# A change to a kernel

A Trainium2 kernel in raw Bass. Each change is traced through the code before it is run; then its result is given, and at the end why.

## The inputs

From the reference program:

~~~python
D_MODEL = 2048
BATCH = 1
SEQ = 256
DEPTH = 1
N_META = 16
EPS = 1e-6
HG_HEADS = 8
HG_KDIM = 128
HG_VDIM = 128
HG_WIDTH_K = HG_HEADS * HG_KDIM
HG_WIDTH_V = HG_HEADS * HG_VDIM
HG_CHUNK = 64
AT_HEADS = 8
AT_HDIM = 128
AT_WIDTH = AT_HEADS * AT_HDIM
IDX_HEADS = 16
IDX_HDIM = 64
IDX_TOPK_MAX = 256
Q_BLOCK = 128
D_FF = 5632
CONV_W = 3
IN_SIZES = (HG_WIDTH_K, HG_WIDTH_K, HG_WIDTH_V, HG_WIDTH_V,
            AT_WIDTH, AT_WIDTH, AT_WIDTH,
            IDX_HEADS * IDX_HDIM, IDX_HDIM, IDX_HEADS,
            D_MODEL, D_MODEL)
D_IN = sum(IN_SIZES)
kernel_name = "hgrn2_dsa_gated_hybrid_block"
_drawn_inputs = setup_inputs
def setup_inputs(seed: int = 0) -> dict:
    key = jax.random.key(seed)
    ks = jax.random.split(key, 20)
    nrm = jax.random.normal
    f32 = jnp.float32
    def gain(k, shape):
        return 1.0 + 0.02 * nrm(k, shape, f32)
    return {
        "x": nrm(ks[0], (BATCH, SEQ, D_MODEL), f32),
        "meta_tokens": nrm(ks[1], (N_META, D_MODEL), f32),
        "attn_norm_w": gain(ks[2], (DEPTH, D_MODEL)),
        "w_in": nrm(ks[3], (DEPTH, D_MODEL, D_IN), f32) * D_MODEL ** -0.5,
        "hgrn_lb_logits": 0.5 * nrm(ks[4], (DEPTH + 1, HG_WIDTH_K), f32),
        "hgrn_norm_w": gain(ks[5], (DEPTH, HG_VDIM)),
        "idx_k_norm_w": gain(ks[6], (DEPTH, IDX_HDIM)),
        "w_branch_hgrn": nrm(ks[7], (DEPTH, HG_WIDTH_V, D_MODEL), f32) * HG_WIDTH_V ** -0.5,
        "w_branch_dsa": nrm(ks[8], (DEPTH, AT_WIDTH, D_MODEL), f32) * AT_WIDTH ** -0.5,
        "w_out": nrm(ks[9], (DEPTH, D_MODEL, D_MODEL), f32) * D_MODEL ** -0.5,
        "ffn_norm_w": gain(ks[10], (DEPTH, D_MODEL)),
        "w_ffn_gate": nrm(ks[11], (DEPTH, D_MODEL, D_FF), f32) * D_MODEL ** -0.5,
        "w_ffn_up": nrm(ks[12], (DEPTH, D_MODEL, D_FF), f32) * D_MODEL ** -0.5,
        "ffn_conv_w": nrm(ks[13], (DEPTH, CONV_W, D_FF), f32) * CONV_W ** -0.5,
        "ffn_conv_b": 0.01 * nrm(ks[14], (DEPTH, D_FF), f32),
        "w_ffn_down": nrm(ks[15], (DEPTH, D_FF, D_MODEL), f32) * D_FF ** -0.5,
        "final_norm_w": gain(ks[16], (D_MODEL,)),
    }
def setup_inputs(seed=0):
    import zlib
    import numpy as np
    out = dict(_drawn_inputs(seed))
    spreads = {}
    factors = {'attn_norm_w': 2.87,
     'hgrn_lb_logits': 2.773,
     'hgrn_norm_w': 6.902,
     'idx_k_norm_w': 3.861,
     'ffn_norm_w': 3.937,
     'ffn_conv_b': 28.5,
     'final_norm_w': 8.42}
    for name, (base, spread) in spreads.items():
        noise = np.random.default_rng([zlib.crc32(name.encode()), seed]).standard_normal(out[name].shape)
        drawn = base * np.exp(spread * noise) if base else spread * noise
        out[name] = __import__('jax').numpy.asarray(drawn.astype(out[name].dtype))
    for name, factor in factors.items():
        out[name] = (out[name] * factor).astype(out[name].dtype)
    return out
~~~

## The kernel

This version passes the check below. Parts that the changes do not touch are left out, as marked.

~~~python
from contextlib import ExitStack
import concourse.bass as bass
from concourse import mybir
F32 = mybir.dt.float32
F32R = mybir.dt.float32r
ACT = mybir.ActivationFunctionType
ALU = mybir.AluOpType
AX = mybir.AxisListType
ds = bass.ds
P = 128
D = 2048
KT = D // P
META, SEQ = 16, 256
T = META + SEQ
T0 = META - 2
TQ = T - T0
HEADS = 8
# ... lines 18 to 20 left out
CH = 16
# ... lines 22 to 24 left out
SCALE = float(P) ** -0.5
BIG = 2.0 ** 100
# ... lines 27 to 51 left out
END = META + P
ZB = HEADS * T * 4
class Steps:
    def __init__(self, sem):
        self.sem, self.base, self.per, self.i, self.j = sem, 0, 0, None, 0
    def enter(self, i, per):
        self.base, self.i, self.per, self.j = self.base + self.j, i, per, 0
    def leave(self, times):
        assert self.j == self.per, (self.j, self.per)
        self.base, self.i, self.j = self.base + self.per * times, None, 0
    def value(self):
        return self.base + self.j if self.i is None else self.i * self.per + (self.base + self.j)
    def link(self, eng, ins):
        ins.then_inc(self.sem, 1)
        self.j += 1
        eng.wait_ge(self.sem, self.value())
def hybrid_block(nc, x, meta_tokens, attn_norm_w, w_in, hgrn_lb_logits, hgrn_norm_w, idx_k_norm_w,
# ... lines 69 to 71 left out
    with ctx:
# ... lines 73 to 75 left out
        def at(name, offset, shape, dt=F32):
            size = 4
            for n in shape[1:]:
                size *= n
            assert offset + size <= SLAB, (name, offset + size)
            return nc.alloc_sbuf_tensor_at(name, shape, dt, offset=ORIGIN + offset, align_bytes=8)
# ... lines 82 to 92 left out
        R = [133120 + ZB * j for j in range(9)]
        m_hi = at("m_hi", R[0], [P, KT, TQ], F32R)
        m_lo = at("m_lo", R[0] + 16512, [P, KT, TQ], F32R)
        BIAS = R[8] + 64
        STG = R[8] + 2304
        CON = STG + 4112
# ... lines 99 to 103 left out
        u_meta = at("u_meta", R[4] + 7680, [P, KT, META])
# ... lines 105 to 116 left out
        relu = [at(f"relu{a}", R[7] + 2176 * a, [P, END + T]) for a in range(2)]
# ... lines 118 to 122 left out
        k_meta = at("k_meta", R[5] + 8192, [P, HEADS, CH])
# ... lines 124 to 129 left out
        z_att = at("z_att", R[4], [P, 24, T])
        iq_st = [at(f"iq_st{a}", STG + 1024 * a, [P, SEQ]) for a in range(2)]
        gate_st = [at(f"gate_st{a}", R[3] + 6144 + 1032 * a, [P, TQ]) for a in range(2)]
        qkv_st = at("qkv_st", STG, [P, 3, T])
        probs = at("probs", R[7], [P, 2, T])
        v_keys = at("v_keys", R[7] + 2176, [P, 3, P])
# ... lines 136 to 142 stand in the diff
        z_g = at("z_g", R[3], [P, HEADS, TQ])
        o_sq = at("o_sq", R[0], [P, HEADS, TQ])
        o_rs = at("o_rs", R[1], [P, HEADS, TQ])
        yh_hi = at("yh_hi", UA, [P, HEADS, TQ], F32R)
# ... lines 147 to 150 left out
        x_sh = [at(f"x_sh{a}", (BIAS, R[4])[a], [P, 4, SEQ]) for a in range(2)]
        xt = [at(f"xt{a}", BIAS + 4096 + 1024 * a, [P, SEQ]) for a in range(2)]
# ... lines 153 to 158 left out
        g_raw = [at(f"g_raw{a}", BIAS + 1032 * a, [P, TQ]) for a in range(2)]
# ... lines 160 to 162 left out
        h_tok = [at(f"h_tok{c}", HRES + 8256 * c, [P, 2, D // 2]) for c in range(2)]
        fin_row = at("fin_row", UA, [P, D])
        f_scr = [at(f"f_scr{a}", UA + 8192 + 2048 * a, [P, 512]) for a in range(2)]
        f_acc = at("f_acc", R[7] + 7232, [P, 2, 4])
# ... lines 167 to 173 stand in the diff
        vec_b = at("vec_b", CON + 1536, [P, V_B])
        vec_c = at("vec_c", CON + 1888, [P, V_C])
        eps = at("eps", CON + 2144, [P, 1])
        spare = at("spare", CON + 2152, [P, 6])
# ... lines 178 to 180 left out
        pairs_meta = at("pairs_meta", CON + 2464, [P, HEADS, 2, CH])
        ps = [ctx.enter_context(nc.psum_tensor(f"ps{i}", [P, 512], F32)) for i in range(8)]
        gate_spill = nc.dram_tensor("gate_spill", (P, 2 * KT, TQ), F32).ap()
        h_spill = nc.dram_tensor("h_spill", (SEQ, D), F32).ap()
        def sem(name):
            return ctx.enter_context(nc.semaphore(name))
# ... lines 187 to 202 left out
        consts = sem("consts")
# ... lines 204 to 267 left out
        v_turned = sem("v_turned")
        logits = sem("logits")
        v_copied = sem("v_copied")
        max_ready = sem("max_ready")
# ... lines 272 to 277 stand in the diff
        ya_ready = sem("ya_ready")
        o_sq_ready = sem("o_sq_ready")
        o_sum = sem("o_sum")
        o_std = sem("o_std")
# ... lines 282 to 320 left out
        pool_step = sem("pool_step")
# ... lines 322 to 354 left out
        def _(sp):
# ... lines 356 to 358 left out
            sp.dma_start(x_tok[0][P - META:P, :], meta_tokens).then_inc(x_in[0], 16)
# ... lines 360 to 368 left out
            def columns(first, count, source, c0):
                with sp.Fori(0, count // 2) as i:
                    for b in range(2):
                        load(2 * i + (first + b), (first + b) % 2, source[:, :, ds(512 * i + (c0 + 256 * b), 256)])
# ... lines 373 to 392 left out
            with sp.Fori(0, 4) as i:
                for b in range(2):
                    p = U_MERGE // 2 + b
                    sp.wait_ge(lo_ready, 4 * i + (2 * p - 2))
                    for branch, src in ((0, bh_cols), (1, bd_cols)):
                        sp.dma_start(raw_b[p % 2][:, branch, :, :], src[:, :, ds(512 * i + 256 * b, 256)])\
                          .then_inc(landed[p % 2], 16)
            columns(U_OUT // 2, 8, wo_cols, 0)
            for half, (u_ff, u_down) in enumerate(((U_FF, U_DOWN), (U_FF2, U_DOWN2))):
                with sp.Fori(0, FH // 2) as i:
                    for b, src in ((0, wg_cols), (1, wu_cols)):
                        load(2 * i + (u_ff // 2 + b), (u_ff // 2 + b) % 2,
                             src[:, :, ds(256 * i + half * FH * P, 256)])
                for j in range(0, FH, 2):
# ... lines 407 to 413 left out
                    if half == 1 and j == 4:
                        sp.wait_ge(projected, u_down)
                        sp.dma_start(fin_row[:], final_norm_w.rearrange("(a n) -> a n", a=1).to_broadcast([P, D]))\
# ... lines 417 to 419 left out
                    sp.wait_ge(done[t], c + 1)
                    sp.dma_start(out[0, P * t:P * t + P, 1024 * c:1024 * c + 1024], h_tok[c][:, t, :])\
                      .then_inc(stored, 16)
            sp.wait_ge(stored, 4 * 16)
# ... lines 424 to 439 stand in the diff
            for j in range(2):
                pool.wait_ge(z_free, U_IQ + j + 3)
                pool.tensor_copy(iq_st[j][:], iq[:, j, 2:TQ]).then_inc(iq_staged, 1)
            pool.wait_ge(z_free, U_QFI + 2)
            with pool.Fori(1, 4) as i:
                for j in range(2):
                    pool.wait_ge(scored, 4 * i + (2 * j - 2))
                    pool.tensor_copy(iq_st[j][:], iq[:, ds(2 * i + j, 1), 2:TQ].rearrange("p a t -> p (a t)"))\
                        .then_inc(iq_staged, 1)
            pool.wait_ge(score_added, IDXH + 2)
            for t in range(2):
                w = END + P * t
                pool.affine_select(out=score[t][:, 0:w], in_=score[t][:, 0:w], compare_op=ALU.is_ge, fill=FUTURE,
                                   base=META + P * t, pattern=[[-1, w]], channel_multiplier=1)\
                    .then_inc(score_masked, 1)
            for t in range(2):
                pool.wait_ge(chosen, t + 1)
                w = END + P * t
                pool.affine_select(out=bias[:, t, 0:w], in_=bias[:, t, 0:w], compare_op=ALU.is_ge, fill=-BIG,
                                   base=META + P * t, pattern=[[-1, w]], channel_multiplier=1)\
                    .then_inc(bias_ready, 1)
            def keep_where(tile, pattern, base, cm, last=False):
                ins = pool.affine_select(out=tile, in_=tile, compare_op=ALU.is_ge, fill=0.0, base=base,
                                         pattern=pattern, channel_multiplier=cm)
                if last:
                    ins.then_inc(masks_made, 1)
                else:
                    steps.link(pool, ins)
            steps.link(pool, pool.memset(masks[:], 1.0))
            steps.link(pool, pool.memset(anti[:], 0.0))
            pool.affine_select(out=anti[:], in_=anti[:], compare_op=ALU.not_equal, fill=1.0, base=1 - P,
                               pattern=[[1, P]], channel_multiplier=1).then_inc(masks_made, 1)
# ... lines 472 to 484 left out
            def stage_head(h):
                for n, t0 in enumerate((T0, 0, 0)):
                    pool.tensor_copy(qkv_st[:, n, t0:T], z_att[:, ds(h + 8 * n, 1), t0:T].rearrange("p a t -> p (a t)"))\
# ... lines 488 to 495 left out
            with pool.Fori(1, 8) as h:
                pool.wait_ge(logits, h)
# ... lines 498 to 523 left out
            def squares(n, tile, last=False):
                pool.wait_ge(out_free, n + 3)
                src = h_res[:, tile, :].rearrange("p a t -> p (a t)")
                ins = pool.tensor_tensor(h_sq[:], src, src, ALU.mult)
# ... lines 528 to 539 left out
            for a in range(4):
                pool.dma_start(xm_sh[32 * a:32 * a + 2, :, :], meta_blocks[a, T0:META, :, :]).then_inc(xm_in, 16)
            pool.wait_ge(projected, U_OUT)
            x_quad(1)
            for n in range(16):
# ... lines 545 to 547 left out
                if n == 15:
                    pool.tensor_copy(spare[:, 5:6], ssq[:, 0:1]).then_inc(ssq_ready, 1)
# ... lines 550 to 559 left out
        def _(pe):
            mm = nc.tensor.matmul
# ... lines 562 to 580 left out
            pe.wait_ge(consts, 4)
            warm_up(3)
            pe.wait_ge(norm_in, 16)
            nc.tensor.transpose(ps[6][:, 0:KT], vec_rows[0:KT, 0, :], ident[0:KT, 0:KT]).then_inc(norm_turned, 1)
# ... lines 585 to 642 left out
            def spread_roots():
                pe.wait_ge(x_diag, 3)
                mm(ps[2][:, 0:T], ones[:], diag[:, P - META:3 * P], start=True, stop=True).then_inc(x_spread, 1)
# ... lines 646 to 662 left out
            products(ps[0][:, 0:TQ], 2, range(8, KT), *tokens(T0)).then_inc(projected, 1)
# ... lines 664 to 756 left out
            def meta_outputs(g):
# ... lines 758 to 760 left out
                for j in range(4):
                    rows = slice(32 * j, 32 * j + CH)
                    mm(ps[2 + j][:, 0:TQ], v_meta[rows, g, :], intra_meta[rows, g, :], start=True, stop=False,
                       skip_group_check=True)
            def outputs(h):
                pe.wait_ge(hv_copied, h + 1)
                o, part = ps[2 + h % 4], intra[h // 4]
                mm(o[:, 2:TQ], v_tok[h % 2][:, 0, :], part[:, h % 4, 0::2, :], start=False, stop=False,
                   skip_group_check=True)
                mm(o[:, 2 + P:TQ], v_tok[h % 2][:, 1, :], part[:, h % 4, 1, :], start=False, stop=True,
# ... lines 771 to 794 left out
            for u in range(32):
# ... lines 796 to 798 left out
                with_jobs(U_GATE + u, T0, gate_jobs(u))
            def o_squares(h):
# ... lines 801 to 803 left out
                mm(ps[2 + h % 2][:, 0:TQ], ones[:], o_sq[:, h, :], start=True, stop=True).then_inc(o_sum, 1)
            def head_logits(h):
                pe.wait_ge(qkv_staged, 3 * (h + 1))
                for m, (a, b) in enumerate(((0, P), (P, 2 * P), (2 * P, T))):
# ... lines 808 to 820 stand in the diff
                if u < 2:
                    pe.wait_ge(gates_free, 32 + u + 1)
                pe.wait_ge(z_free, n - 32 + 1)
                with_jobs(n, T0 if u < 8 else 0, attention_jobs(u))
            for i in range(2):
                for u in range(4):
                    def turn_p(i=i, u=u):
                        pe.wait_ge(p_ready, 4 * i + (u + 1))
                        pe.wait_ge(v_copied, 8 * i + 2 * (u + 1))
                        for t in range(2):
# ... lines 831 to 838 stand in the diff
                        pe.wait_ge(ya_ready, 4 * i + (u + 1))
                        mm(ps[2][:, 0:TQ], v_keys[:, 0, :], p_first, start=True, stop=False, skip_group_check=True)
                        mm(ps[2][:, TQ - END:TQ], v_keys[:, 1, :], p_next, start=False, stop=False,
                           skip_group_check=True)
                        mm(ps[2][:, TQ - CH:TQ], v_keys[:, 2, :], p_last, start=False, stop=True,
# ... lines 844 to 846 left out
                    project(4 * i + n, n % 4, n % 2, T0, ((0, 13), (13, KT)), (turn_p, values))
                    if 4 * i + u < HEADS - 1:
                        head_logits(4 * i + u + 1)
# ... lines 850 to 896 left out
            for half, (u_ff, u_down) in enumerate(((U_FF, U_DOWN), (U_FF2, U_DOWN2))):
# ... lines 898 to 902 left out
                if half == 0:
# ... lines 904 to 909 left out
                    mm(ps[4][:, 0:TQ], ones[:], h_sq[:], start=False, stop=True).then_inc(ssq_sum, 1)
# ... lines 911 to 955 left out
        def _(act):
            activation = nc.scalar.activation
            def settle():
                act.wait_ge(consts, 4)
# ... lines 960 to 994 left out
            act.wait_ge(consts, 4)
            activation(spare[:, 0:1], eps[:], ACT.Sqrt).then_inc(gates_free, 2)
            activation(spare[:, 1:2], eps[:], ACT.Copy).then_inc(relu_done, 4)
# ... lines 998 to 1000 left out
            activation(junk[:], x_tok[0][:], ACT.Square, accum_out=rstat[:, 0:1]).then_inc(x_sum, 1)
# ... lines 1002 to 1013 left out
            activation(u_hi[:, :, 0:META], u_meta[:], ACT.Copy).then_inc(meta_rounded, 1)
# ... lines 1015 to 1023 left out
            activation(w_hi[2][:, 0:8, :], raw[1][:, 0:8, 0:P], ACT.Copy).then_inc(hi_half, 1)
            act.wait_ge(landed[1], landed_by[1])
            activation(w_hi[2][:, 8:KT, :], raw[1][:, 8:KT, 0:P], ACT.Copy).then_inc(hi_ready, 1)
            round_unit(3, 3, landed_by[1])
            activation(junk[:], x_tok[1][:], ACT.Square, accum_out=rstat[:, 1:2]).then_inc(x_sum, 1)
            act.wait_ge(x_sum, 3)
            activation(rstat[:, 3:6], rstat[:, 0:3], ACT.Sqrt, bias=eps[:], scale=1.0 / D).then_inc(x_std, 1)
# ... lines 1031 to 1034 left out
            activation(lb[:, 1:3, :], lb[:, 1:3, :], ACT.Exp).then_inc(lb_exp, 1)
            ahead(2)
            act.wait_ge(key_sum, 1)
            activation(k_rs[:], ps[2][:, 0:T], ACT.Sqrt, bias=eps[:], scale=1.0 / 64).then_inc(key_std, 1)
            for n in range(3, 10):
                ahead(n)
            def score_unit(i, u, split):
                act.wait_ge(scored, 4 * i + (u + 1))
                act.wait_ge(score_added, 4 * i + (u + 1))
                activation(relu[u % 2][:], ps[2 + u][:, 0:END + T], ACT.Relu).then_inc(relu_done, 1)
                split()
            loop(U_QFI, 4, 4, score_unit)
            for u in range(8):
# ... lines 1048 to 1053 left out
                if u == 2:
                    activation(z_q[:, :, T0:T], z_q[:, :, T0:T], ACT.Silu).then_inc(sig_ready, 1)
                if u == 5:
                    act.wait_ge(sig_ready, 3)
                    for h in range(HEADS):
                        activation(logs[:, h, :], sig[:, h, :], ACT.Ln, scale=lb[:, 3, h:h + 1],
                                   bias=lb[:, 1, h:h + 1]).then_inc(log_ready, 1)
            def level_decays(level):
                m, x = 1 << level, xs[level % 2]
                act.wait_ge(span_ready, 2 * level + 2)
                activation(x[:, 0, :, :], x[:, 0, :, :], ACT.Exp).then_inc(decay_ready, 1)
# ... lines 1065 to 1068 left out
                else:
                    act.wait_ge(summed, level)
                    src, dst = logs[:, :, END:T], x[:, 1, :, :]
                activation(dst, src, ACT.Exp).then_inc(decay_ready, 1)
            def copy_v(h):
# ... lines 1074 to 1076 left out
                activation(v_tok[h % 2][:], ps[6 + h % 2][:, 0:2 * P].rearrange("p (a b) -> p a b", a=2),
                           ACT.Copy).then_inc(hv_copied, 1)
            def take_o(h):
                act.wait_ge(o_made, h + 1)
                activation(z_v[:, h, T0:T], ps[2 + h % 4][:, 0:TQ], ACT.Copy).then_inc(o_out, 1)
            act.wait_ge(forget_ready, HEADS)
            for u in range(32):
# ... lines 1084 to 1087 left out
                if u == 10:
                    act.wait_ge(meta_span, 3)
                    activation(k_meta[:], k_meta[:], ACT.Exp).then_inc(meta_decay, 1)
                    activation(pairs_meta[:, :, 0, 0:CH - 1], pairs_meta[:, :, 0, 0:CH - 1], ACT.Exp)\
                        .then_inc(meta_decay, 1)
                    activation(pairs_meta[:, :, 1, :], pairs_meta[:, :, 1, :], ACT.Exp).then_inc(meta_decay, 1)
                if u == 16:
                    act.wait_ge(gram_done, LEVELS)
                    for g in range(2):
                        activation(intra[g][:, :, 2, :], ps[4 + g][:].rearrange("p (h t) -> p h t", h=4), ACT.Copy)\
                            .then_inc(top_taken, 1)
                    act.wait_ge(summed, LEVELS)
                    activation(xq_all[:], logs[:, :, META:T], ACT.Exp).then_inc(all_decay, 1)
                if u == 19:
                    act.wait_ge(meta_done, 1)
                    for g in range(2):
                        activation(intra_meta[:, g, 2:TQ], ps[2 + g][:, 0:SEQ], ACT.Copy).then_inc(meta_taken, 1)
                if u == 20:
                    act.wait_ge(pm_done, 1)
                    activation(intra_meta[:, :, 0:2], ps[6][:, 0:4].rearrange("p (g t) -> p g t", t=2), ACT.Copy)\
                        .then_inc(meta_taken, 1)
                    act.wait_ge(vm_done, 1)
                    activation(v_meta[:], ps[7][:, 0:2 * P].rearrange("p (g c) -> p g c", g=2), ACT.Copy)\
# ... lines 1111 to 1117 left out
                act.wait_ge(projected, n + 1)
                activation(gate_st[b][:], ps[n % 2][:, 0:TQ], ACT.Copy).then_inc(gates_free, 1)
                act.wait_ge(gates_free, u + 3)
                act.dma_start(gate_spill[:, u, :], gate_st[b][:]).then_inc(spilled[b], 16)
# ... lines 1122 to 1127 stand in the diff
                if u % 3 == 2:
                    act.wait_ge(o_sum, h + 1)
                    activation(o_rs[:, h, :], ps[2 + h % 2][:, 0:TQ], ACT.Sqrt, bias=eps[:], scale=1.0 / P)\
                        .then_inc(o_std, 1)
            def head_unit(i, u, split):
                h1 = 4 * i + (u + 1)
                act.wait_ge(v_turned, h1)
                activation(v_keys[:, 0:2, :], ps[6][:, 0:2 * P].rearrange("p (a b) -> p a b", a=2), ACT.Copy)\
                    .then_inc(v_copied, 1)
                activation(v_keys[0:CH, 2, :], ps[6][0:CH, 2 * P:3 * P], ACT.Copy).then_inc(v_copied, 1)
                act.wait_ge(max_ready, h1)
# ... lines 1139 to 1149 stand in the diff
                act.wait_ge(pv_done, h1)
# ... lines 1151 to 1156 stand in the diff
                if h < HEADS:
                    activation(z_g[:, h, :], z_g[:, h, :], ACT.Silu).then_inc(g_ready, 1)
                if h:
                    act.wait_ge(o_gated, h)
                    activation(yh_hi[:, h - 1, :], z_v[:, h - 1, T0:T], ACT.Copy).then_inc(yh_hi_ready, 1)
# ... lines 1162 to 1167 left out
            for n in range(16):
# ... lines 1169 to 1171 left out
                activation(m_hi[:, n, :], gates[n % 4][:, 0, :], ACT.Copy).then_inc(mh_ready, 1)
# ... lines 1173 to 1180 left out
            for u in range(16):
                act.wait_ge(out_free, u + 3)
                activation(u2_hi[:, u, :], h_res[:, u, :], ACT.Copy, scale=vec_a[:, V_FFN + u:V_FFN + u + 1])\
# ... lines 1184 to 1189 left out
            activation(h_rs[:], ps[4][:, 0:TQ], ACT.Sqrt, bias=eps[:], scale=1.0 / D).then_inc(h_std, 1)
            def squares(c, u, ts=(0, 1)):
                for t in ts:
# ... lines 1193 to 1196 left out
                    activation(f_scr[n % 2][:].rearrange("p (g c) -> p g c", c=P), chunk_cols(c, t, u), ACT.Square,
                               accum_out=f_acc[:, t, 2 * c + u:2 * c + u + 1]).then_inc(f_sq_ready, 1)
# ... lines 1199 to 1219 left out
            for t in range(2):
# ... lines 1221 to 1223 left out
                activation(f_rs[:, t:t + 1], f_ss[:, t:t + 1], ACT.Sqrt, bias=eps[:], scale=1.0 / D).then_inc(f_std, 1)
# ... lines 1225 to 1229 left out
        def _(dve):
            v = nc.vector
            steps = Steps(dve_step)
            link = lambda ins: steps.link(dve, ins)
            def rest(n, m):
                dve.wait_ge(hi_ready, n + 1)
                v.tensor_tensor(w_lo[m % 4][:], raw[(m // 2) % 2][:, :, P * (m % 2):P * (m % 2) + P],
                                w_hi[m % 4][:].bitcast(F32), ALU.subtract).then_inc(lo_ready, 1)
# ... lines 1238 to 1242 left out
            v.memset(x_tok[0][0:P - META, :], 0.0).then_inc(meta_zeroed, 1)
            v.memset(lb[:], 0.0).then_inc(ff_taken, 4)
            v.memset(spare[:, 2:3], 0.0).then_inc(merge_free, 2)
            v.memset(spare[:, 3:4], 0.0).then_inc(out_free, 2)
# ... lines 1247 to 1249 left out
            for b in range(4):
                dve.wait_ge(meta_turned, b + 1)
                v.tensor_tensor(u_meta[:, 4 * b:4 * b + 4, :],
                                ps[b][:].rearrange("p (k t) -> p k t", t=P)[:, :, P - META:P],
                                vec_a[:, V_ATTN + 4 * b:V_ATTN + 4 * b + 4].rearrange("p (k t) -> p k t", t=1)
                                .to_broadcast([P, 4, META]), ALU.mult).then_inc(meta_weighted, 1)
            def rest_x(n):
                k, part, toks = x_part(n)
                dve.wait_ge(uh_ready, n)
                v.scalar_tensor_tensor(u_lo[:, k, toks], part, vec_a[:, V_ATTN + k:V_ATTN + k + 1],
                                       u_hi[:, k, toks].bitcast(F32), ALU.mult, ALU.subtract).then_inc(ul_ready, 1)
# ... lines 1261 to 1264 left out
            for n in range(EARLY + 1, KT + EARLY + 1):
                if n == EARLY + 5:
                    dve.wait_ge(key_hi, 1)
                    v.tensor_tensor(w_lo[0][:, 0:8, 0:KEYS], raw[0][:, 0:8, 0:KEYS], w_hi[0][:, 0:8, 0:KEYS].bitcast(F32),
                                    ALU.subtract).then_inc(key_lo, 1)
                rest_x(n)
            dve.wait_ge(hi_half, 1)
            v.tensor_tensor(w_lo[2][:, 0:8, :], raw[1][:, 0:8, 0:P], w_hi[2][:, 0:8, :].bitcast(F32),
                            ALU.subtract).then_inc(lo_half, 1)
            v.scalar_tensor_tensor(junk2[:], x_tok[2][:], 1.0, x_tok[2][:], ALU.mult, ALU.mult,
                                   accum_out=rstat[:, 2:3]).then_inc(x_sum, 1)
            dve.wait_ge(lo_ready, 2)
            dve.wait_ge(hi_ready, 3)
            v.tensor_tensor(w_lo[2][:, 8:KT, :], raw[1][:, 8:KT, 0:P], w_hi[2][:, 8:KT, :].bitcast(F32),
                            ALU.subtract).then_inc(lo_ready, 1)
            rest(3, 3)
            dve.wait_ge(x_std, 1)
            v.reciprocal(rstat[:, 0:3], rstat[:, 3:6]).then_inc(x_rstd, 1)
            dve.wait_ge(x_rstd, 1)
            for t in range(3):
                v.tensor_scalar(diag[:, P * t:P * t + P], ident[:], rstat[:, t:t + 1], None, ALU.mult).then_inc(x_diag, 1)
# ... lines 1286 to 1290 left out
            def take_iq(n):
                dve.wait_ge(projected, n + 1)
                v.tensor_tensor(iq[:, n - U_IQ, :], ps[n % 2][:, 0:TQ], x_rs[:, T0:T], ALU.mult).then_inc(z_free, 1)
# ... lines 1294 to 1302 left out
            v.tensor_tensor(lb[:, 2, :], vec_a[:, V_LB1:V_LB1 + 8], lb[:, 0, :], ALU.subtract).then_inc(lb_diff, 1)
# ... lines 1304 to 1325 left out
            def add_score(i, t0):
                for u in range(4):
# ... lines 1328 to 1330 left out
                    for t in range(2):
                        w = END + P * t
                        ins = v.scalar_tensor_tensor(score[t][:, 0:w], relu[u % 2][:, END * t:END * t + w],
# ... lines 1334 to 1348 left out
            for u in range(8):
# ... lines 1350 to 1352 left out
                if u < 4:
                    top_keys(u // 2, 4)
                    if u % 2:
# ... lines 1356 to 1358 left out
                        v.tensor_scalar(bias[:, t, 0:w], bias[:, t, 0:w], -BIG, None, ALU.add).then_inc(chosen, 1)
# ... lines 1360 to 1376 left out
            def spans(level):
# ... lines 1378 to 1381 left out
                if level < 7:
                    for a, out in ((0, x[:, 0, :, :]), (1, x[:, 0, :, ::-1])):
                        c = halves(logs[:, :, META + P * a:META + P * a + P], m)
                        v.tensor_tensor(halves(out, m)[:, :, :, 0, :],
                                        c[:, :, :, 0, m - 1:m].to_broadcast([P, HEADS, 64 // m, m]), c[:, :, :, 0, :],
                                        ALU.subtract).then_inc(span_ready, 1)
                else:
                    v.tensor_tensor(x[:, 0, :, :], logs[:, :, END - 1:END].to_broadcast([P, HEADS, P]),
                                    logs[:, :, META:END], ALU.subtract).then_inc(span_ready, 2)
            def weigh(level):
                m, x = 1 << level, xs[level % 2]
                dve.wait_ge(decay_ready, 2 * level + 2)
                if level < 7:
# ... lines 1395 to 1399 left out
                    v.tensor_tensor(xq, xq, halves(z_q[:, :, META:T], m)[:, :, :, 1, :], ALU.mult).then_inc(x_made, 1)
                else:
                    v.tensor_tensor(x[:, 0, :, :], x[:, 0, :, :], z_k[:, :, META:END], ALU.mult).then_inc(x_made, 2)
                    v.tensor_tensor(x[:, 1, :, :], x[:, 1, :, :], z_q[:, :, END:T], ALU.mult).then_inc(x_made, 1)
            def sum_up(level):
# ... lines 1405 to 1407 left out
                v.tensor_tensor(c[:, :, :, 1, :], c[:, :, :, 1, :],
                                c[:, :, :, 0, m - 1:m].to_broadcast([P, HEADS, n, m]), ALU.add).then_inc(summed, 1)
            def take_level(level):
# ... lines 1411 to 1414 left out
                for g in range(2):
                    dve.wait_ge(gram_taken, 2 * level - 1 + g) if level else dve.wait_ge(intra_zeroed, 2)
                    v.copy_predicated(halves(intra[g][:, :, 0:2, :].rearrange("p h a t -> p h (a t)"), m)[:, :, :, 1, :],
                                      masks[:, level:level + 1, :].bitcast(mybir.dt.int32)
                                      .rearrange("p a (n m) -> p a n m", m=m).to_broadcast([P, 4, P // m, m]),
                                      ps[2 + 2 * (level % 2) + g][:].rearrange("p (h n m) -> p h n m", h=4, m=m))\
                        .then_inc(gram_taken, 1)
            def take_diagonal(g):
                dve.wait_ge(diag_done, g + 1)
                dve.wait_ge(gram_taken, 14)
                for a, mask in ((0, ident), (1, anti)):
                    v.copy_predicated(intra[g][:, :, a, :],
                                      mask[:].bitcast(mybir.dt.int32).rearrange("p (a t) -> p a t", a=1)
                                      .to_broadcast([P, 4, P]),
# ... lines 1429 to 1431 left out
            for u in range(32):
# ... lines 1433 to 1435 left out
                if u == 9:
                    dve.wait_ge(summed, 4)
                    v.tensor_tensor(k_meta[:], logs[:, :, META - 1:META].to_broadcast([P, HEADS, CH]),
                                    logs[:, :, 0:META], ALU.subtract).then_inc(meta_span, 1)
                    link(v.memset(pairs_meta[:, :, 0, CH - 1:CH], 0.0))
                    for t in range(2):
                        w = CH - 1 + t
                        v.tensor_tensor(pairs_meta[:, :, t, 0:w], logs[:, :, w - 1:w].to_broadcast([P, HEADS, w]),
                                        logs[:, :, 0:w], ALU.subtract).then_inc(meta_span, 1)
                if u == 11:
                    dve.wait_ge(meta_decay, 3)
                    v.tensor_tensor(k_meta[:], k_meta[:], z_k[:, :, 0:META], ALU.mult).then_inc(meta_made, 1)
                    for t in range(2):
                        w = CH - 1 + t
                        p = pairs_meta[:, :, t, 0:w]
                        link(v.tensor_tensor(p, p, z_k[:, :, 0:w], ALU.mult))
                        link(v.tensor_tensor(p, p, z_q[:, :, w - 1:w].to_broadcast([P, HEADS, w]), ALU.mult))
                    v.tensor_copy(spare[:, 4:5], spare[:, 3:4]).then_inc(meta_made, 1)
# ... lines 1454 to 1459 left out
                if u == 16:
                    dve.wait_ge(all_decay, 1)
                    v.tensor_tensor(xq_all[:], xq_all[:], z_q[:, :, META:T], ALU.mult).then_inc(xq_ready, 1)
                if u in (17, 19):
                    take_diagonal((u - 17) // 2)
            def mask_logits(h):
# ... lines 1466 to 1483 stand in the diff
                        dve.wait_ge(spilled[b], 16 * 16)
                    link(v.memset(stat[:], 1.0))
                    v.memset(stat[:, 3:4], 0.0).then_inc(ya_ready, 1)
                    mask_logits(0)
                dve.wait_ge(projected, m + 1)
                v.tensor_tensor(z_att[:, u, t0:T], ps[m % 2][:, 0:T - t0], x_rs[:, t0:T], ALU.mult).then_inc(z_free, 1)
                if u % 3 == 2:
                    dve.wait_ge(o_std, h + 1)
                    link(v.reciprocal(o_rs[:, h, :], o_rs[:, h, :]))
                    v.scalar_tensor_tensor(z_v[:, h, T0:T], z_v[:, h, T0:T], vec_a[:, V_HGN:V_HGN + 1], o_rs[:, h, :],
                                           ALU.mult, ALU.mult).then_inc(o_normed, 1)
            for h in range(HEADS):
# ... lines 1496 to 1507 stand in the diff
                dve.wait_ge(ya_hi_ready, h + 1)
                v.tensor_tensor(ya_lo[:, h, :], ps[2][:, 0:TQ], ya_hi[:, h, :].bitcast(F32), ALU.subtract)\
                    .then_inc(ya_ready, 1)
            dve.wait_ge(o_normed, HEADS)
            for h in range(HEADS + 1):
                if h < HEADS:
                    o = z_v[:, h, T0:T]
                    dve.wait_ge(g_ready, h + 1)
                    v.tensor_tensor(o, o, z_g[:, h, :], ALU.mult).then_inc(o_gated, 1)
                if h:
                    dve.wait_ge(yh_hi_ready, h)
                    v.tensor_tensor(yh_lo[:, h - 1, :], z_v[:, h - 1, T0:T], yh_hi[:, h - 1, :].bitcast(F32),
                                    ALU.subtract).then_inc(yh_ready, 1)
            for n in range(16):
# ... lines 1522 to 1527 left out
                v.tensor_tensor(g[:, 0, :], g[:, 0, :], g[:, 1, :], ALU.add).then_inc(m_sum, 1)
# ... lines 1529 to 1532 left out
                v.tensor_tensor(m_lo[:, n, :], g[:, 0, :], m_hi[:, n, :].bitcast(F32), ALU.subtract).then_inc(m_ready, 1)
            for u in range(16):
# ... lines 1535 to 1545 left out
                v.tensor_tensor(h[:, 0:2], ps[6 + u % 2][:, 0:2], xm[:, u, 0:2], ALU.add)
                v.tensor_tensor(h[:, 2:TQ], ps[6 + u % 2][:, 2:TQ], xt[u % 2][:], ALU.add).then_inc(out_free, 1)
                dve.wait_ge(u2h_ready, u + 1)
                v.scalar_tensor_tensor(u2_lo[:, u, :], h, vec_a[:, V_FFN + u:V_FFN + u + 1], u2_hi[:, u, :].bitcast(F32),
                                       ALU.mult, ALU.subtract).then_inc(u2l_ready, 1)
# ... lines 1551 to 1555 left out
            link(v.reciprocal(h_rs[:], h_rs[:]))
            for half, (u_ff, u_down) in enumerate(((U_FF, U_DOWN), (U_FF2, U_DOWN2))):
# ... lines 1558 to 1596 left out
                def add(c, u, t, half=half):
                    h = chunk_cols(c, t, u)
                    bank = ps[down_bank(half, c, u, t)][:].rearrange("p (g c) -> p g c", c=P)
                    v.tensor_tensor(h, bank, h, ALU.add).then_inc(down_added, 1)
# ... lines 1601 to 1618 left out
            for t in range(2):
# ... lines 1620 to 1623 left out
                v.tensor_reduce(f_ss[:, t:t + 1], f_acc[:, t, :], AX.X, ALU.add).then_inc(f_sum, 1)
                dve.wait_ge(f_std, t + 1)
                v.reciprocal(f_rs[:, t:t + 1], f_rs[:, t:t + 1]).then_inc(f_rs_ready, 1)
# ... lines 1627 to 1647 left out
~~~

## The check

Each version is built for the chip and then run in the instruction-level simulator with its race detector on. The run must end, and the outputs must be finite and agree with the reference within bounds. A version can fail by a data race, a semaphore race, a deadlock, NaN or inf, wrong values, a read of memory that it has not written, or a refusal by the build. The simulator fills memory that was never written with NaN and refuses most reads of bytes that still belong to an earlier tile.

## Change 1, to the kernel above

~~~diff
--- before.py
+++ after.py
@@ -136,7 +136,9 @@
         p_rows = at("p_rows", R[7] + 3712, [P, CH + TQ + END])
         p_last, p_first = p_rows[:, 0:CH], p_rows[:, CH:CH + TQ]
         p_next = p_rows[:, CH + TQ:CH + TQ + END]
-        probs2 = at("probs2", R[7] + 6792, [2, CH])
+        probs2 = at("probs2", R[7] + 5520, [P, 2, CH])
+        p_meta = at("p_meta", R[7] + 5648, [CH, 2, P])
+        stat2 = at("stat2", R[7] + 6928, [P, 4])
         stat = at("stat", R[7] + 6880, [P, 12])
         ya_hi = at("ya_hi", R[4], [P, HEADS, TQ], F32R)
         ya_lo = at("ya_lo", R[5], [P, HEADS, TQ], F32R)
@@ -167,7 +169,7 @@
         f_ss = at("f_ss", R[7] + 7264, [P, 2])
         f_rs = at("f_rs", R[7] + 7272, [P, 2])
         bias = at("bias", BIAS, [P, 2, T])
-        bias2 = at("bias2", BIAS + 2176, [2, CH])
+        bias2 = at("bias2", BIAS + 2176, [P, CH])
         ident = at("ident", CON, [P, P])
         ones = at("ones", CON + 512, [P, P])
         vec_a = at("vec_a", CON + 1152, [P, V_A])
@@ -272,6 +274,12 @@
         exp_done = sem("exp_done")
         p_ready = sem("p_ready")
         p_turned = sem("p_turned")
+        meta_scored = sem("meta_scored")
+        meta_masked = sem("meta_masked")
+        meta_exp = sem("meta_exp")
+        meta_probs = sem("meta_probs")
+        meta_rows = sem("meta_rows")
+        meta_kept = sem("meta_kept")
         p_copied = sem("p_copied")
         pv_done = sem("pv_done")
         ya_hi_ready = sem("ya_hi_ready")
@@ -424,16 +432,13 @@
         @block.gpsimd
         def _(pool):
             steps = Steps(pool_step)
-            for tile in (ident, bias2):
-                pool.memset(tile[:], 0.0).then_inc(pool_step, 1)
+            pool.memset(ident[:], 0.0).then_inc(pool_step, 1)
             pool.memset(ones[:], 1.0).then_inc(consts, 1)
             pool.memset(eps[:], EPS).then_inc(consts, 1)
-            pool.wait_ge(pool_step, 2)
-            steps.base = 2
+            pool.wait_ge(pool_step, 1)
+            steps.base = 1
             pool.affine_select(out=ident[:], in_=ident[:], compare_op=ALU.not_equal, fill=1.0, base=0,
-                               pattern=[[-1, P]], channel_multiplier=1).then_inc(consts, 1)
-            pool.affine_select(out=bias2[:], in_=bias2[:], compare_op=ALU.is_ge, fill=-BIG, base=T0,
-                               pattern=[[-1, CH]], channel_multiplier=1).then_inc(consts, 1)
+                               pattern=[[-1, P]], channel_multiplier=1).then_inc(consts, 2)
             pool.wait_ge(hi_ready, 2)
             pool.tensor_tensor(w_lo[0][:, 8:KT, 0:KEYS], raw[0][:, 8:KT, 0:KEYS], w_hi[0][:, 8:KT, 0:KEYS].bitcast(F32),
                                ALU.subtract).then_inc(lo_ready, 2)
@@ -808,13 +813,27 @@
                     ins = nc.tensor.transpose(ps[6][0:b - a, P * m:P * m + P], qkv_st[:, 2, a:b], ident[:])
                 ins.then_inc(v_turned, 1)
                 for t in range(2):
-                    mm(ps[4 + t][:, 0:END + P * t], qkv_st[:, 0, META + P * t:META + P * t + P],
-                       qkv_st[:, 1, 0:END + P * t], start=True, stop=True)
-                mm(ps[4][0:2, T:T + CH], qkv_st[:, 0, T0:META], qkv_st[:, 1, 0:CH],
-                   start=True, stop=True).then_inc(logits, 1)
+                    ins = mm(ps[4 + t][:, 0:END + P * t], qkv_st[:, 0, META + P * t:META + P * t + P],
+                             qkv_st[:, 1, 0:END + P * t], start=True, stop=True)
+                ins.then_inc(logits, 1)
+            def meta_logits():
+                for h in range(HEADS):
+                    ins = mm(ps[7][32 * (h % 4):32 * (h % 4) + 32, CH * (h // 4):CH * (h // 4) + CH],
+                             z_att[:, h, T0:T0 + 32], z_att[:, HEADS + h, 0:CH], start=True, stop=True)
+                ins.then_inc(meta_scored, 1)
+            def turn_meta():
+                pe.wait_ge(meta_probs, 1)
+                for g in range(2):
+                    ins = nc.tensor.transpose(ps[7][0:CH, P + P * g:2 * P + P * g], probs2[:, g, :], ident[:])
+                ins.then_inc(meta_rows, 1)
+            def first_head():
+                turn_meta()
+                head_logits(0)
             def attention_jobs(u):
+                if u == 20:
+                    return [(8, meta_logits)]
                 if u == 23:
-                    return [(6, lambda: head_logits(0))]
+                    return [(6, first_head)]
                 return [(8, lambda: o_squares(u // 3))] if u % 3 == 1 else []
             for u in range(24):
                 n = U_ATT + u
@@ -831,8 +850,7 @@
                             nc.tensor.transpose(ps[6][:, P * t:P * t + P], probs[:, t, 0:P], ident[:])
                         nc.tensor.transpose(ps[6][:, 2 * P:3 * P], probs[:, 1, P:2 * P], ident[:])
                         nc.tensor.transpose(ps[6][0:CH, 3 * P:4 * P], probs[:, 0, P:END], ident[:])
-                        nc.tensor.transpose(ps[7][0:CH, 0:P], probs[:, 1, 2 * P:T], ident[:])
-                        nc.tensor.transpose(ps[7][0:CH, P:P + 2], probs2[:], ident[0:2, 0:2]).then_inc(p_turned, 1)
+                        nc.tensor.transpose(ps[7][0:CH, 0:P], probs[:, 1, 2 * P:T], ident[:]).then_inc(p_turned, 1)
                     def values(i=i, u=u):
                         pe.wait_ge(o_std, HEADS)
                         pe.wait_ge(p_copied, 8 * i + 2 * (u + 1))
@@ -1122,6 +1140,9 @@
             for u in range(24):
                 h = u // 3
                 ahead(U_ATT + u)
+                if u == 21:
+                    act.wait_ge(meta_masked, 1)
+                    activation(probs2[:], probs2[:], ACT.Exp).then_inc(meta_exp, 1)
                 if u % 3 == 0:
                     act.wait_ge(o_out, h + 1)
                     activation(o_sq[:, h, :], z_v[:, h, T0:T], ACT.Square).then_inc(o_sq_ready, 1)
@@ -1139,11 +1160,10 @@
                 for t in range(2):
                     activation(probs[:, t, 0:END + P * t], probs[:, t, 0:END + P * t], ACT.Exp, bias=stat[:, t:t + 1],
                                accum_out=stat[:, 4 + t:5 + t]).then_inc(exp_done, 1)
-                activation(probs2[:], probs2[:], ACT.Exp, bias=stat[0:2, 2:3], accum_out=stat[0:2, 6:7])\
-                    .then_inc(exp_done, 1)
                 split()
                 act.wait_ge(p_turned, h1)
-                activation(p_rows[0:CH, 0:CH + 2], ps[7][0:CH, P - CH:P + 2], ACT.Copy)
+                activation(p_last[0:CH, :], ps[7][0:CH, P - CH:P], ACT.Copy)
+                activation(p_first[0:CH, 0:2], p_meta[:, ds(i, 1), 32 * u:32 * u + 2].rearrange("p a t -> p (a t)"), ACT.Copy)
                 activation(p_next[0:CH, 0:CH], ps[6][0:CH, 4 * P - CH:4 * P], ACT.Copy)
                 activation(p_first[:, 2:TQ], ps[6][:, 0:2 * P], ACT.Copy).then_inc(p_copied, 1)
                 activation(p_next[:, CH:END], ps[6][:, 2 * P:3 * P], ACT.Copy).then_inc(p_copied, 1)
@@ -1151,6 +1171,10 @@
                 settle()
                 activation(ya_hi[:, ds(4 * i + u, 1), :].rearrange("p a t -> p (a t)"), ps[2][:, 0:TQ], ACT.Copy)\
                     .then_inc(ya_hi_ready, 1)
+            act.wait_ge(meta_rows, 1)
+            activation(p_meta[:], ps[7][0:CH, P:3 * P].rearrange("p (g t) -> p g t", g=2), ACT.Copy)\
+                .then_inc(meta_kept, 1)
+            act.wait_ge(meta_kept, 1)
             loop(U_G, 4, 2, head_unit)
             act.wait_ge(z_free, U_MERGE - 32 + 2)
             for h in range(HEADS + 1):
@@ -1466,18 +1490,38 @@
                 dve.wait_ge(logits, h + 1)
                 for t in range(2):
                     w = END + P * t
-                    v.scalar_tensor_tensor(probs[:, t, 0:w], ps[4 + t][:, 0:w], SCALE, bias[:, t, 0:w],
-                                           ALU.mult, ALU.add)
-                link(v.scalar_tensor_tensor(probs2[:], ps[4][0:2, T:T + CH], SCALE, bias2[:], ALU.mult, ALU.add))
+                    ins = v.scalar_tensor_tensor(probs[:, t, 0:w], ps[4 + t][:, 0:w], SCALE, bias[:, t, 0:w],
+                                                 ALU.mult, ALU.add)
+                    if t == 1:
+                        link(ins)
                 for t in range(2):
-                    v.tensor_reduce(stat[:, t:t + 1], probs[:, t, 0:END + P * t], AX.X, ALU.max)
-                link(v.tensor_reduce(stat[0:2, 2:3], probs2[:], AX.X, ALU.max))
-                v.tensor_scalar(stat[:, 0:3], stat[:, 0:3], -1.0, None, ALU.mult).then_inc(max_ready, 1)
+                    ins = v.tensor_reduce(stat[:, t:t + 1], probs[:, t, 0:END + P * t], AX.X, ALU.max)
+                link(ins)
+                v.tensor_scalar(stat[:, 0:2], stat[:, 0:2], -1.0, None, ALU.mult).then_inc(max_ready, 1)
+            def spread(tile):
+                return tile.rearrange("p (g a) -> p g a", a=1).to_broadcast([P, 2, CH])
             dve.wait_ge(o_made, HEADS)
             for u in range(24):
                 m, h = U_ATT + u, u // 3
                 ahead(m, m)
                 t0 = T0 if u < 8 else 0
+                if u == 20:
+                    link(v.memset(bias2[:], 0.0))
+                    for j in range(4):
+                        ins = v.memset(bias2[32 * j:32 * j + 1, T0 + 1:CH], -BIG)
+                    link(ins)
+                if u == 21:
+                    dve.wait_ge(meta_scored, 1)
+                    link(v.scalar_tensor_tensor(probs2[:], ps[7][:, 0:2 * CH].rearrange("p (g k) -> p g k", g=2), SCALE,
+                                                bias2[:].rearrange("p (g k) -> p g k", g=1).to_broadcast([P, 2, CH]),
+                                                ALU.mult, ALU.add))
+                    link(v.tensor_reduce(stat2[:, 0:2], probs2[:], AX.X, ALU.max))
+                    v.tensor_tensor(probs2[:], probs2[:], spread(stat2[:, 0:2]), ALU.subtract).then_inc(meta_masked, 1)
+                if u == 22:
+                    dve.wait_ge(meta_exp, 1)
+                    link(v.tensor_reduce(stat2[:, 2:4], probs2[:], AX.X, ALU.add))
+                    link(v.reciprocal(stat2[:, 2:4], stat2[:, 2:4]))
+                    v.tensor_tensor(probs2[:], probs2[:], spread(stat2[:, 2:4]), ALU.mult).then_inc(meta_probs, 1)
                 if u == 23:
                     dve.wait_ge(bias_ready, 2)
                     for b in range(2):
@@ -1496,12 +1540,12 @@
                 m = U_G + h
                 if h:
                     mask_logits(h)
-                dve.wait_ge(exp_done, 3 * (h + 1))
-                link(v.reciprocal(stat[:, 8:11], stat[:, 4:7]))
+                dve.wait_ge(exp_done, 2 * (h + 1))
+                link(v.reciprocal(stat[:, 8:10], stat[:, 4:6]))
                 for t in range(2):
                     w = END + P * t
-                    v.tensor_scalar(probs[:, t, 0:w], probs[:, t, 0:w], stat[:, 8 + t:9 + t], None, ALU.mult)
-                v.tensor_scalar(probs2[:], probs2[:], stat[0:2, 10:11], None, ALU.mult).then_inc(p_ready, 1)
+                    ins = v.tensor_scalar(probs[:, t, 0:w], probs[:, t, 0:w], stat[:, 8 + t:9 + t], None, ALU.mult)
+                ins.then_inc(p_ready, 1)
                 ahead(m, m)
                 dve.wait_ge(projected, m + 1)
                 v.tensor_tensor(z_g[:, h, :], ps[m % 2][:, 0:TQ], x_rs[:, T0:T], ALU.mult).then_inc(z_free, 1)
~~~

### Trace

1. Hunks in order.
- H1: `probs2` becomes [P,2,CH] at R[7]+5520; new `p_meta` [CH,2,P] at +5648, `stat2` [P,4] at +6928.
- H2: `bias2` becomes [P,CH] at BIAS+2176.
- H3: six new semaphores.
- H4: Pool drops the `bias2` memset and select; `ident` select adds 2 to `consts`; `pool_step` base 1.
- H5: PE: `logits` moves to the t=1 matmul; `meta_logits` (ps[7], u=20), `turn_meta` (ps[7], u=23).
- H6: `p_turned` moves to the fifth transpose.
- H7: ACT Exp on `probs2` at u=21.
- H8: ACT drops the third Exp; ps[7] copy split in two, one part from `p_meta`.
- H9: ACT fills `p_meta` from ps[7].
- H10: DVE: `mask_logits` links; `bias2` memsets u=20; softmax of `probs2` u=21, 22.
- H11: `exp_done` 2 per head; `p_ready` moves.

2. Bytes. END=144, T=272, T0=14, TQ=258, ZB=8704. `p_rows` is 16+258+144=418 floats, 1672 bytes, ending at 3712+1672=5384. `probs2` takes 128 bytes, 5520..5648. `p_meta` takes 1024, 5648..6672. `stat` is 6880..6928, `stat2` 6928..6944, below `f_acc` at 7232. `relu` ends at 2176+1664=3840. `bias2` is 64 bytes, BIAS+2176..2240; BIAS=R[8]+64, so it ends at R[8]+2304=STG exactly, the same 64 bytes per row as before. All offsets are multiples of 8. None of these overlaps a printed tensor of the attention phase; other tenants of R[7] and BIAS in the HGRN phase are left out.

3. Pool counts. `consts`: ones 1, eps 1, select 2, total 4, matching `pe.wait_ge(consts, 4)` and ACT's. The value 4 needs all three increments. One memset gives `pool_step` 1, waited as 1, base 1. The removed block carried no waits beyond `pool_step`. Closed.

4. Does `meta_logits` read finished `z_att`? It reads heads 0..7 and 8..15, written by DVE at u=0..15, each with `z_free`. The DVE write for n is met by `z_free >= m+1` style counting: `take_iq(n)` and the Pool wait `U_IQ + j + 3` give write n reaching `z_free` = n+3 early on, and PE waits `z_free, n - 32 + 1`, covering write n-2 after the 32 gate units. At u=20 that covers u=18, so units 0..15 are done. Columns: q at T0:T0+32 = 14..46, written as `t0 = T0 if u < 8`; k at 0:16, written from 0. All initialised.

5. Operand legality. Outputs: h=0 partitions 0..32 cols 0:16; h=3 partitions 96..128; h=4 partitions 0..32 cols 16:32; h=7 96..128 cols 16:32. K=128, M=32, N=16, fp32. The Trainium skill, "TensorE: Matmul & The Clock Gate", gives 0/32/64/96 as column tile positions taken from the output's start partition, so 96 is listed. The same page carries a warning that quadrant 3 of the xbus column groups is marked not supported, and measures three-column tiling beside a 4×4 case. A refusal at partition 96 is therefore a possibility that the printed lines do not decide. Each matmul has start and stop; h=4 clears bits of quadrant 0 but not h=0's data, and nothing accumulates.

6. Is ps[7] free at u=20? Earlier readers include ACT's `copy_v` (ps[6+h%2]) and the `v_meta` copy. PE's `outputs(h)` waits `hv_copied, h + 1` up to 8, in the gate loop before this one. The `v_meta` copy's semaphore and the wait in `meta_outputs` are left out; PE reads `v_meta` there. `o_squares` uses ps[2], ps[3]; projections ps[0], ps[1]. No printed conflict.

7. DVE u=20. The whole memset is linked, then four memsets on partitions 0, 32, 64, 96, column 15:16. They are disjoint; the last is linked. The Trainium skill, "PSUM — Partial Sum Buffer", gives the VectorE queue as strict FIFO, and a wait on the last of a group is the form `take`n here for the three before it; the reader sits one unit later, after `link`s with higher `dve_step` values. Values: row 32j is token 14, which may see keys 0..14, so key 15 is masked. Row 32j+1 is token 15, seeing all 16. The old select kept 14+p-k>=0: the same mask. Rows 2..31 are finite filler.

8. Does the `bias2` memset race with earlier users of those bytes? `bias` ends at BIAS+2176 and Pool's selects touch only 0:w of it. In the old code `bias2` partitions 0..1 lived from the start to the attention, so no tenant overlapped those bytes in that span; tensors with P partitions include partitions 0..1. `x_sh[0]` and `xt` at BIAS belong to the later out-projection. Closed by lifetime.

9. Softmax chain. PE u=20 `meta_scored`=1; DVE u=21 reads ps[7][:,0:32], all 128 partitions written; max, subtract, `meta_masked`; ACT u=21 Exp; `meta_exp`; DVE u=22 sum, reciprocal, multiply; `meta_probs`; PE u=23. Each same-engine step is linked. Sums are at least 1, exp(-2^100)=0, so no inf. Two SBUF inputs all start at partition 0.

10. Deadlock? ACT at u=21 blocks after `ahead(U_ATT+21)` until DVE u=21, which needs PE job 8 of unit 20 and DVE's `ahead(m, m)`. `ahead` bodies are left out. If ACT's lookahead is a units and DVE's `rest` needs `hi_ready` for m+a, ACT's `ahead` at u=21 has produced it before blocking. DVE u=22 calls `ahead` before waiting `meta_exp`: it needs ACT's u=22 `ahead`, which follows the Exp, available. PE u=23 waits `meta_probs`: DVE u=22 needs only `projected` up to u=21 plus u=20's `o_std` 7 from ACT u=20. ACT's `ahead` at u=22 needs a weight slot freed by earlier projections. No cycle shows.

11. `turn_meta`. Writes ps[7][0:16,128:256] and [256:384]; input [128,16], output [16,128]. DVE's bank read is ordered by links into `meta_probs`. ACT reads 128:384 after `meta_rows`. The next PE write to bank 7 is `turn_p` head 0, after `p_ready` 1, after `exp_done` 2, from ACT Exps issued after `act.wait_ge(meta_kept, 1)`. Ordered. The copy stands after ACT's u=23 `o_sum` wait of 8, made at u=22. Reachable.

12. `p_meta[:, i, 32u:32u+2]`: head 4i+u has g=h//4=i, partition 32(h%4)=32u. i=0,u=0 gives cols 0:2; i=1,u=3 gives 96:98 of g=1, head 7. Correct. Old copy 0:18 from ps[7] 112:130 equals `p_last` 0:16 plus `p_first` 0:2. Neither new copy increments, as the old one did not; two `p_copied` increments follow on ACT. Whether `i` is a register is left out; `ds(4 * i + u, 1)` on ACT is the neighbouring dynamic form, on a later dim of a P-partition tensor, while this one is an input on 16 partitions.

13. Counts per head. `logits` one per head on the last matmul; matmuls complete in order. `exp_done` 2, 4, ..16 against `2 * (h + 1)`. `max_ready`, `p_ready`, `p_turned` one each. In `mask_logits` the t=0 writes are followed by a linked t=1, the pattern before had the linked third. `stat[:, 4:6]` comes from `accum_out`. Pool's `wait_ge(logits, h)` still covers every read of `qkv_st`.

14. Weighing. No count, byte range or index is wrong on printed lines. The riskiest new access is the matmul output at partition 96 (step 5), a possible build refusal; next the bank-7 reuse, closed by `act.wait_ge(meta_kept, 1)` and `pe.wait_ge(meta_probs, 1)`; then hidden tenants of R[7]+5520..6672. No fault is certain, so a pass is forecast, with refusal the main alternative.

Verdict before the run: it passes the check (chance of passing: 57 in 100).

### Result

The version passed the check.

## Why change 1 passed

A near version failed with a data race:

~~~text
RaceCondition: Serialization hazard (Pool instruction with Q7 core 2 writing SBUF partitions 32-47 then Pool instruction with Q7 core 0 writing SBUF partitions 32-47): the earlier instruction is Pool instruction #10 and engine Pool is only synchronized with Pool instructions through #6 when the current instruction issues; two Q7 cores both reading, or both writing, the same 16 SBUF partitions at the same time can corrupt data and hang the Pool engine (seen on trn2 hardware). Make the Pool engine wait for the earlier instruction's completion before it issues the current one.
Earlier instruction:
[cut]
~~~

From that version to this one:

~~~diff
--- before.py
+++ after.py
@@ -433,15 +433,11 @@
         def _(pool):
             steps = Steps(pool_step)
-            for tile in (ident, bias2):
-                pool.memset(tile[:], 0.0).then_inc(pool_step, 1)
+            pool.memset(ident[:], 0.0).then_inc(pool_step, 1)
             pool.memset(ones[:], 1.0).then_inc(consts, 1)
             pool.memset(eps[:], EPS).then_inc(consts, 1)
-            pool.wait_ge(pool_step, 2)
-            steps.base = 2
+            pool.wait_ge(pool_step, 1)
+            steps.base = 1
             pool.affine_select(out=ident[:], in_=ident[:], compare_op=ALU.not_equal, fill=1.0, base=0,
-                               pattern=[[-1, P]], channel_multiplier=1).then_inc(consts, 1)
-            for j in range(4):
-                pool.memset(bias2[32 * j:32 * j + 1, T0 + 1:CH], -BIG)
-            pool.memset(spare[:, 5:6], 0.0).then_inc(consts, 1)
+                               pattern=[[-1, P]], channel_multiplier=1).then_inc(consts, 2)
             pool.wait_ge(hi_ready, 2)
             pool.tensor_tensor(w_lo[0][:, 8:KT, 0:KEYS], raw[0][:, 8:KT, 0:KEYS], w_hi[0][:, 8:KT, 0:KEYS].bitcast(F32),
@@ -1510,4 +1506,9 @@
                 ahead(m, m)
                 t0 = T0 if u < 8 else 0
+                if u == 20:
+                    link(v.memset(bias2[:], 0.0))
+                    for j in range(4):
+                        ins = v.memset(bias2[32 * j:32 * j + 1, T0 + 1:CH], -BIG)
+                    link(ins)
                 if u == 21:
                     dve.wait_ge(meta_scored, 1)
~~~

The easiest place to break was the new mask `bias2`, now [P, CH], which needs four single-partition writes at partitions 0, 32, 64 and 96. The near version issued them on Pool, `pool.memset(bias2[32 * j:32 * j + 1, T0 + 1:CH], -BIG)`, with no wait among them or after the `ident` select.

The rule comes from the message: two Q7 cores must not write the same 16 partitions at once. Cores count from the operand's start partition, so the memset starting at 32 runs on core 0, while a full-width instruction writes partitions 32 to 47 with core 2. The printed part of the message names no lines. The j=1 memset is the only printed Pool memset that starts at partition 32, so it fits the later instruction. The earlier one is a full-width write that `pool.wait_ge(pool_step, 2)` does not cover, likely the `affine_select` on `ident`, which stands nearest. The hazard is real on trn2.

This version moves the writes to VectorE at `u == 20`. `link(v.memset(bias2[:], 0.0))` orders the zero fill before the four writes, and `link(ins)` orders the last of them before the reader at `u == 21`. The reworked opening of the Pool block keeps full-width operands. The two-partition select on `bias2` in the earlier kernel started at partition 0, where the core map matches that of the full tiles. With its removal, the `ident` select adds 2, so `consts` still reaches 4. The chip was not run.

The trace in hindsight. The forecast was right. Steps 3, 7 and 11 decided it, though the trace never named the Pool core hazard that the move to VectorE avoids. Step 7 holds: `link(ins)` follows the four writes, and since 20 % 3 is 2, `link(v.reciprocal(o_rs[:, h, :], o_rs[:, h, :]))` also stands before the reader. Step 8 overstates in "Closed by lifetime": its argument excludes tenants that touch partitions 0 and 1, while `bias2` now spans 128, and a tenant used only above them would stand in left-out lines. Steps 4, 6, 10 and 12 rested on left-out lines. The result settles, for the build and simulator only, the partition 96 output, the tenants of R[7] and the absence of deadlock.

To carry over. When a change adds Pool memsets or selects whose operand starts at a partition other than 0, check that a wait or an explicit drain stands between each and the earlier Pool instructions in which another Q7 core writes the same 16 partitions, in any tensor. If such writes move to VectorE, check the waits between the fill, the narrow writes and the first reader.
